# A change to a kernel

A Trainium2 kernel in raw Bass. Each change is traced through the code before it is run; then its result is given, and at the end why.

## The inputs

From the reference program:

~~~python
D_MODEL = 1024
BATCH = 1
SEQ = 256
DEPTH = 2
DEC_BATCH = 8
DEC_SEQ = 4
PAST_LEN = 2048
PAGE_SIZE = 128
N_EVEN = (DEPTH + 1) // 2
N_ODD = DEPTH // 2
H_A = 4
DK_A = D_MODEL // 16
DV_A = D_MODEL // 8
GK_RANK = 16
GATE_NORM = 16.0
GLA_CHUNK = 16
POOL_WINDOWS = (2, 4, 8, 16)
POOL_CH = D_MODEL // 2
POOL_GROUP = POOL_CH // len(POOL_WINDOWS)
POOL_BUF = max(POOL_WINDOWS) - 1
IN_A = 2 * H_A * DK_A + 2 * H_A * DV_A + GK_RANK + POOL_CH
MIX_A = H_A * DV_A + POOL_CH
H_C = 4
DK_C = D_MODEL // H_C
DV_C = 2 * DK_C
RET_CHUNK = 64
IN_C = 2 * H_C * DK_C + 2 * H_C * DV_C
MIX_C = H_C * DV_C
N_EXPERTS = 64
N_GROUPS = 8
TOPK_GROUPS = 4
TOP_K = 8
D_EXPERT = D_MODEL // 4
D_SHARED = D_MODEL // 4
ROUTED_SCALE = 2.5
P_DIM = 256
ALPHA = (2.0 * DEPTH) ** 0.25
BETA = (8.0 * DEPTH) ** -0.25
NORM_EPS = 1e-5
kernel_name = 'gla_pool_retnet_moe_deepnorm_step'
F32 = jnp.float32
~~~

The reference program's inputs, by name, type and shape:

~~~text
x_prompt: float32 [1, 256, 1024]
x_sample: float32 [8, 4, 1024]
state_gla: float32 [1, 8, 4, 64, 128]
state_pool: float32 [1, 8, 15, 512]
state_ret: float32 [1, 8, 4, 256, 512]
p_prompt: float32 [2, 1, 256, 256]
p_sample: float32 [2, 8, 4, 256]
w_in_a: float32 [1, 1024, 2064]
w_gk2: float32 [1, 16, 256]
b_gk: float32 [1, 256]
g_norm_a: float32 [1, 128]
w_pool: float32 [1, 4, 128, 128]
b_pool: float32 [1, 4, 128]
pool_scale: float32 [1, 512]
w_out_a: float32 [1, 1024, 1024]
w_in_c: float32 [1, 1024, 6144]
w_out_c: float32 [1, 2048, 1024]
ln1_g: float32 [2, 1024]
ln1_b: float32 [2, 1024]
ln2_g: float32 [2, 1024]
ln2_b: float32 [2, 1024]
w_router: float32 [2, 1024, 64]
router_bias: float32 [2, 64]
w_exp_gate: float32 [2, 64, 1024, 256]
w_exp_up: float32 [2, 64, 1024, 256]
w_exp_down: float32 [2, 64, 256, 1024]
w_sh_gate: float32 [2, 1024, 256]
w_sh_up: float32 [2, 1024, 256]
w_sh_down: float32 [2, 256, 1024]
w_ple_gate: float32 [2, 1024, 1024]
w_ple_proj: float32 [2, 256, 1024]
~~~

## The kernel

This version passes the check below. Parts that the changes do not touch are left out, as marked.

~~~python
from contextlib import ExitStack
import numpy as np
import concourse.bass as bass
from concourse import mybir
F32 = mybir.dt.float32
F32R = mybir.dt.float32r
U32 = mybir.dt.uint32
I32 = mybir.dt.int32
ALU = mybir.AluOpType
ACT = mybir.ActivationFunctionType
AX = mybir.AxisListType
P = 128
D = 1024
# ... lines 14 to 17 left out
TS = NSEQ * DSEQ
T = SEQ + TS
CH = [(0, 128), (128, 128), (256, TS)]
ORD = (2, 0, 1)
KC = D // P
DEPTH = 2
H = 4
# ... lines 25 to 33 left out
E = 64
# ... lines 35 to 42 left out
BLK = 64
PAIRS = E // 2
MOE_PANELS = 3 * PAIRS - 1
SLOTS = 6
PW = 4096
# ... lines 48 to 54 stand in the diff
        self.ap, self.size, self.at = ap, size, 0
    def take(self, n):
        a = self.ap[:, self.at:self.at + n]
        self.at += n
        assert self.at <= self.size, (self.at, self.size)
        return a
def constants():
# ... lines 62 to 88 left out
    ds = np.zeros((P, H, TS))
# ... lines 90 to 122 left out
def group_order():
    g = []
    def xt(tag, chunks):
        g.extend((tag, j, q) for j in chunks for q in range(2))
    def out(tag, chunks=range(3)):
        g.extend((tag, j, n) for j in chunks for n in range(2))
# ... lines 129 to 131 left out
    for l in range(DEPTH):
# ... lines 133 to 150 left out
        else:
            for kind, h, i in odd_schedule():
# ... lines 153 to 164 left out
                elif kind == "norm":
                    g.append(("rms", h, i))
                elif kind in ("out", "fold"):
                    g.append((f"out{l}", "fold" if kind == "fold" else h, i))
                else:
                    g.append((kind, h, i))
        if l % 2 == 0:
            out(f"out{l}")
# ... lines 173 to 179 stand in the diff
        out(f"pw{l}", ORD)
        g.extend((f"fold{l}", n) for n in range(2))
        for j in ORD:
            xt(f"xTc{l}", (j,))
            out(f"pg{l}", (j,))
    return g
ODD_GROUPS = ("qkh", "vv", "vstrips", "gg", "ratt", "kT", "kTs", "roT", "roTs", "sn", "sp", "rms", "out1")
def plan_groups():
    at, used, nxt, banks = {}, [0] * 8, 0, 8
    for name in group_order():
# ... lines 190 to 196 stand in the diff
        else:
            banks = 7 if name[0] in ODD_GROUPS else 8
            b = nxt % banks
            nxt += 1
        at[name] = (b, used[b])
        used[b] += 1
# ... lines 203 to 218 left out
def trunk(nc, A, O, C):
    GRP = plan_groups()
    PANELS = plan_panels()
    NUM, n = {}, 0
    for name, _ in PANELS:
# ... lines 224 to 233 left out
    with ExitStack() as ctx:
# ... lines 235 to 237 left out
        def sem(*name):
            key = "_".join(map(str, name))
            if key not in names:
                names[key] = ctx.enter_context(nc.semaphore(key))
            return names[key]
        W = sb("weights", SLOTS * PW)
        Xb = sb("x_tok", 3 * D)
        XTb = sb("x_feat", KC * T)
        LNb = sb("ln_rows", 2 * D)
        CC = sb("const", C[0].shape[1])
        SIDE = sb("side", 2048)
        SMb = sb("small", 480)
        ASZ = 16830
        AR = sb("arena", ASZ)
# ... lines 252 to 257 stand in the diff
        cc = Cut(CC[:, :], C[0].shape[1])
        ident, tri = cc.take(P), cc.take(P)
        iota = cc.take(BLK * 5)
        slotc = cc.take(3)
# ... lines 262 to 269 left out
        rbias = sm.take(E)
# ... lines 271 to 273 left out
        colmax, flagf = sm.take(1), sm.take(1)
        flagi = sm.take(1).bitcast(I32)
# ... lines 276 to 344 left out
        SC, SEL, MK, MR, MSK, CUM = (a.take(3 * E).rearrange("p (j e) -> p j e", j=3) for _ in range(6))
        G8 = a.take(24 * 8).rearrange("p (g k) -> p g k", g=24)
        GS, RK = a.take(24), a.take(24)
        GT8, GE8 = (a.take(192) for _ in range(2))
# ... lines 349 to 359 stand in the diff
        HH = [a.take(DE) for _ in range(2)]
        HT = [a.take(2 * P).rearrange("p (c t) -> p c t", c=2) for _ in range(2)]
        YS = [SIDE[:, D * i:D * i + D] for i in range(2)]
        XGT = [XTb[:, D * i:D * i + D].rearrange("p (c t) -> p c t", c=KC) for i in range(2)]
        a = Cut(AR[:, mark:], ASZ - mark)
        YK = [a.take(TOPK * w).rearrange("p (k n) -> p k n", k=TOPK) for w in (YW, D - YW)]
        YS4 = XTb[:, 0:2 * D].rearrange("p (k n) -> p k n", k=2)
# ... lines 367 to 371 left out
        bank_full = [sem("bank_full", b) for b in range(8)]
        bank_free = [sem("bank_emptied", b) for b in range(8)]
        slot_full = [sem("panel_landed", s) for s in range(SLOTS)]
        phase_end = sem("phase_end")
        def bank(name):
            return PS[:, GRP[name][0], :]
# ... lines 378 to 386 left out
        def full(eng, name):
            b, u = GRP[name]
            eng.wait_ge(bank_full[b], u + 1)
        def emptied(eng, name):
            b, u = GRP[name]
            eng.wait_ge(bank_free[b], u + 1)
# ... lines 393 to 395 left out
        class Steps:
# ... lines 397 to 403 left out
            def run(self, ins):
                ins.then_inc(self.sem, 1)
                self.n += 1
                self.last = (self.sem, self.n)
            def free(self, ins, name):
                b, u = GRP[name]
                ins.then_inc(bank_free[b], 1)
                self.last = (bank_free[b], u + 1)
# ... lines 412 to 418 left out
            def tell(self, ins, s):
                k = self.counts.get(id(s), 0) + 1
                self.counts[id(s)] = k
                ins.then_inc(s, 1)
                self.last = (s, k)
            def phase(self):
                self.phases += 1
                self.after.nop().then_inc(phase_end, 1)
# ... lines 427 to 439 left out
        def tokens(eng, dst, src, s):
            pr, sa = src
            eng.dma_start(dst[:, 0:2, :], pr.rearrange("(j p) n -> p j n", p=P)).then_inc(s, 16)
            eng.dma_start(dst[0:TS, 2, :], sa).then_inc(s, 16)
# ... lines 444 to 447 left out
        def norm_rows(eng, l, k):
            for i, nm in enumerate((f"ln{k}_g", f"ln{k}_b")):
                eng.dma_start(norm_place(l, k)[i], A[nm][l:l + 1, :].broadcast_to([P, D])).then_inc(sem("ln_in", l, k), 16)
        @block.sync
        def _(sp):
            def wait_slot(num):
                if num >= SLOTS:
                    g = LAST[num - SLOTS]
                    if g[0].startswith("moe"):
                        sp.wait_ge(bank_full[g[2]], GRP[(g[0],)][g[2]] + g[1] + 1)
# ... lines 458 to 479 left out
            tokens(sp, X, (A["x_prompt"][0], A["x_sample"].rearrange("b s d -> (b s) d")), sem("x_in"))
            for l in range(DEPTH):
                if l % 2 == 0:
# ... lines 483 to 485 left out
                    sp.dma_start(wglr, wi.rearrange("(p c) n -> p c n", c=KC)[:, :, GCOL:GCOL + RANK]).then_inc(g, 16)
                    sp.dma_start(wgk2[0:RANK, :], A["w_gk2"][0]).then_inc(g, 16)
                    sp.dma_start(bgk, A["b_gk"][0].rearrange("(f p) -> p f", p=P), allow_slow_non_contiguous=True).then_inc(g, 16)
                    panel(("qk",), split_cols(wi, 0))
                    sp.dma_start(CE, C[1]).then_inc(sem("even_table"), 16)
                    sp.dma_start(spl[0:NSEQ * PBUF, :], A["state_pool"][0].rearrange("b t c -> (b t) c")).then_inc(sem("old_inputs"), 16)
                    panel(("v",), split_cols(wi, VCOL))
                    sp.dma_start(gnorm, A["g_norm_a"][0].rearrange("(p o) -> p o", o=1), allow_slow_non_contiguous=True).then_inc(s, 16)
                    sp.dma_start(bpool, A["b_pool"][0].rearrange("g p -> p g"), allow_slow_non_contiguous=True).then_inc(s, 16)
                    sp.dma_start(pscale, A["pool_scale"][0].rearrange("(g p) -> p g", p=P), allow_slow_non_contiguous=True).then_inc(s, 16)
                    sp.dma_start(wpool.rearrange("p (g n) -> p g n", g=4), A["w_pool"][0].rearrange("g c d -> c g d")).then_inc(s, 16)
                    panel(("u",), split_cols(wi, UCOL))
                    for f in range(2):
                        for r in range(2):
                            sp.dma_start(gs0[64 * r:64 * r + 64, f, :, :],
                                         A["state_gla"][0][:, 2 * f + r].rearrange("b k v -> k b v")).then_inc(s, 16)
# ... lines 502 to 517 left out
                base = GRP[(f"moe{l}",)]
                def expert_panel(num, e0, k, dst=None, s=None):
# ... lines 520 to 525 left out
                    for q, (w, e) in enumerate(halves):
                        if isinstance(e, int):
                            src = w[l, e:e + 1]
                        else:
                            src = w[l, bass.ds(e, 1)]
                        c = KC if k < 2 else 2
                        sp.dma_start(dst[:, 2048 * q:2048 * q + 2048],
                                     src.rearrange("o (p c) n -> (o p) (c n)", c=c)).then_inc(s, 16)
                for pr in range(2):
# ... lines 535 to 543 stand in the diff
                def two_pairs(it):
                    for u in range(2):
                        for k in range(3):
                            if isinstance(it, int) and u == 1 and k == 2:
                                continue
                            b = 5 if k == 2 else 2
                            sp.wait_ge(bank_full[b], base[b] + u - 1 + 2 * it)
                            expert_panel(n0 + 3 * u + k, 4 * it + 2 * u, k)
                with sp.Fori(1, PAIRS // 2 - 1) as it:
                    two_pairs(it)
                two_pairs(PAIRS // 2 - 1)
                tp = lambda w: w.rearrange("(f p) n -> p f n", p=P)
                panel((f"dp{l}",), two(tp(A["w_sh_down"][l]), tp(A["w_ple_proj"][l]),
                                       lambda x: x.rearrange("p (f n) -> p f n", f=2)))
                for n in range(2):
# ... lines 559 to 565 stand in the diff
                    with sp.Fori(0, 4) as m:
                        with sp.Fori(0, PAIRS) as pr:
                            sp.wait_ge(sem("ov_y", l), m * PAIRS + pr + 1)
                            for k in range(3):
# ... lines 570 to 576 left out
                    sp.wait_ge(sem("ov_y", l), 4 * PAIRS + 1)
# ... lines 578 to 811 left out
        def _(pe):
            st = Steps(pe, None)
            order = iter(group_order())
            def begin(name):
                assert next(order) == name, name
                b, u = GRP[name]
                if u:
                    pe.wait_ge(bank_free[b], u)
                return PS[:, b, :]
            def end(ins, name):
                b, u = GRP[name]
                ins.then_inc(bank_full[b], 1)
                st.last = (bank_full[b], u + 1)
            def transpose_x(tag, j, ready=None):
# ... lines 826 to 828 left out
                xc = X[0:r, j, :].rearrange("p (m c) -> p c m", c=KC)
# ... lines 830 to 869 left out
            for l in range(DEPTH):
# ... lines 871 to 883 left out
                            tok((f"out{l}", j, n), lambda c: MTE[:, c, o:o + r], lambda c: w[:, c, :], r, 8)
                    fold(f"out{l}")
                st.phase()
# ... lines 887 to 893 stand in the diff
                    for c in range(KC):
                        last = pe.matmul(ps[0:r, E * j:E * j + E], XT[:, c, o:o + r], wr[:, c, :],
                                         start=(c == 0), stop=(c == KC - 1))
                end(last, (f"router{l}",))
                landed(pe, (f"shgu{l}",))
                sg = wp(NUM[(f"shgu{l}",)]).rearrange("p (m c n) -> p m c n", m=2, c=KC)
                def shared(f):
# ... lines 901 to 913 stand in the diff
                        pe.matmul(ps[0:r, E * j:E * j + E], ones[:, 0:r], MSK[:, jj, :], start=(jj == 0), stop=False)
                    last = pe.matmul(ps[0:r, E * j:E * j + E], tri[0:r, 0:r], MSK[0:r, j, :], start=(j == 0), stop=True)
                for f in range(2):
# ... lines 917 to 923 stand in the diff
                n0 = NUM[(f"moe{l}",)]
# ... lines 925 to 932 stand in the diff
                    for c in range(4):
                        for j, (o, r) in enumerate(CH):
# ... lines 935 to 940 stand in the diff
                        for s in range(2):
                            rhs = w[s].rearrange("p (m c n) -> p m c n", m=2, c=KC)[:, :, c, :]
                            last = pe.matmul(ps[64 * s:64 * s + 64, :], XGT[u][:, c, 64 * s:64 * s + 64], rhs,
                                             start=(c == 0), stop=(c == KC - 1))
                    return last
                def turn_hidden(u, ps):
                    hc = HH[u].rearrange("p (m c) -> p c m", c=2)
                    for c in range(2):
                        last = pe.transpose(ps[:, c * P:c * P + P], hc[:, c, :], ident)
                    return last
                def down(u, n, w, ps):
                    wd = w.rearrange("p (s c n) -> p s c n", s=2, c=2)
                    for c in range(2):
                        for s in range(2):
# ... lines 955 to 964 stand in the diff
                for b in range(7):
                    pe.wait_ge(bank_free[b], base[b])
                def two_pairs(it):
# ... lines 968 to 976 stand in the diff
                            n = n0 + 3 * u + k
# ... lines 978 to 985 stand in the diff
                        pe.wait_ge(bank_free[3], base[3] + pr + 1)
                        if isinstance(it, int) and u == 1:
                            wd = LASTW
                            pe.wait_ge(sem("last_down_in"), 32 * (l + 1))
                        else:
                            n = n0 + 3 * u + 2
                            wd = wp(n)
                            pe.wait_ge(slot_full[n % SLOTS], 32 * (n // SLOTS + 1) + 32 * it)
                        for h in range(2):
                            pe.wait_ge(bank_free[4 + h], base[4 + h] + pr)
                            down(u, h, wd, PS[:, 4 + h, :]).then_inc(bank_full[4 + h], 1)
# ... lines 997 to 1008 stand in the diff
                            pe.wait_ge(sem("ov_onehot", l), s + 1)
                            meta(0, pr, PS[:, 6, :]).then_inc(sem("ov_meta", l), 1)
                            rows(0, 0, PS[:, 0, :])
                            rows(0, 1, PS[:, 1, :]).then_inc(sem("ov_rows", l), 1)
                            pe.wait_ge(sem("ov_xgt", l), s + 1)
                            pe.wait_ge(sem("ov_w", l), 96 * s + 96)
                            gate_up(0, last_panels[0:2], PS[:, 2, :]).then_inc(sem("ov_gu", l), 1)
                            pe.wait_ge(sem("ov_hidden", l), s + 1)
                            turn_hidden(0, PS[:, 3, :]).then_inc(sem("ov_hT", l), 1)
                            pe.wait_ge(sem("ov_hTc", l), s + 1)
                            down(0, 0, last_panels[2], PS[:, 4, :])
                            down(0, 1, last_panels[2], PS[:, 5, :]).then_inc(sem("ov_y", l), 1)
                    pe.wait_ge(sem("ov_yc", l), 4 * PAIRS)
# ... lines 1022 to 1051 left out
        def _(act):
# ... lines 1053 to 1061 left out
            def norm_root(l, k, i, j):
                act.wait_ge(sem("variance", l, k), i + 1)
                st.tell(act.activation(rstd[:, j:j + 1], bnag[:, 2 * j + 1:2 * j + 2], ACT.Sqrt, bias=eps), sem("std", l, k))
# ... lines 1065 to 1069 left out
            for l in range(DEPTH):
# ... lines 1071 to 1073 left out
                if l % 2 == 0:
# ... lines 1075 to 1078 left out
                    st.tell(st.after.activation(LB, LB, ACT.Ln, bias=ones[:, 0:1]), sem("log_term"))
                    act.wait_ge(sem("summed"), 1)
                    st.tell(act.activation(EB, LB, ACT.Exp, scale=1.0 / 16), sem("decays"))
                    st.tell(act.activation(EN, LB, ACT.Exp, scale=-1.0 / 16), sem("decays"))
                    act.wait_ge(sem("to_end"), 1)
                    st.tell(act.activation(KDF, KDF, ACT.Exp, scale=1.0 / 16), sem("decays"))
# ... lines 1085 to 1108 left out
                    for name, hs, ts in ((("oT", 0), slice(0, 2), slice(0, SEQ)), (("oT", 1), slice(2, 4), slice(0, SEQ)),
# ... lines 1110 to 1113 left out
                        st.tell(act.activation(SQE[:, hs, ts], ps, ACT.Square), sem("sq"))
# ... lines 1115 to 1125 left out
                else:
                    def one_sequence(h, b):
# ... lines 1128 to 1131 left out
                        st.tell(copy(KDB[b % 2], KH, scale=own_k[:, b:b + 1]), sem("sequence_keys"))
                    act.wait_ge(sem("odd_in"), 16)
                    for kind, h, i in odd_schedule():
# ... lines 1135 to 1165 left out
                        elif kind == "outp":
                            for g in range(2):
# ... lines 1168 to 1171 left out
                                st.tell(act.activation(RSQ[:, 2 * g:2 * g + 2, 0:SEQ], ps, ACT.Square), sem("squares", 0))
                                st.free(copy(ROT[:, 2 * g:2 * g + 2, 0:SEQ], ps), ("roT", h, g))
                        elif kind == "outs":
# ... lines 1175 to 1178 left out
                            st.tell(act.activation(RSQ[:, :, SEQ:T], ps, ACT.Square), sem("squares", 1))
# ... lines 1180 to 1189 left out
                            norm_root(l, 1, h, h)
                if l % 2 == 0:
                    for j in range(3):
                        if j == 2:
# ... lines 1194 to 1204 stand in the diff
                def shared(f):
                    full(act, (f"sh{l}", f))
                    st.free(act.activation(HSf[:, f, :], bank((f"sh{l}", f))[:, 0:T], ACT.Silu), (f"sh{l}", f))
                for f in range(2):
                    shared(f)
                full(act, (f"pT{l}",))
# ... lines 1211 to 1216 left out
                base = GRP[(f"moe{l}",)]
                def rows(u, q, ps):
                    return copy(XGT[u][:, 4 * q:4 * q + 4, :], ps.rearrange("p (c t) -> p c t", c=4))
                for q in range(2):
                    full(act, (f"rows{l}", q))
                    st.free(rows(0, q, bank((f"rows{l}", q))), (f"rows{l}", q))
                def two_pairs(it):
                    for u in range(2):
# ... lines 1225 to 1243 stand in the diff
                        with act.Fori(0, PAIRS) as pr:
                            s = m * PAIRS + pr
                            act.wait_ge(sem("ov_rows", l), s + 1)
                            rows(0, 0, PS[:, 0, :])
                            rows(0, 1, PS[:, 1, :]).then_inc(sem("ov_xgt", l), 1)
                            act.wait_ge(sem("ov_gu", l), s + 1)
                            act.activation(HS[0], PS[:, 2, 0:DE], ACT.Silu).then_inc(sem("ov_silu", l), 1)
                            act.wait_ge(sem("ov_hT", l), s + 1)
                            copy(HT[0], PS[:, 3, 0:256].rearrange("p (c t) -> p c t", c=2)).then_inc(sem("ov_hTc", l), 1)
# ... lines 1253 to 1280 left out
        def even_dve(dve, st, TT, TSc, STT):
# ... lines 1282 to 1286 left out
            st.tell(STT(LB, LX, -1.0, LX, ALU.mult, ALU.max), sem("gate_logits"))
# ... lines 1288 to 1293 left out
            for f in range(2):
                st.after
                ins = dve.tensor_tensor_scan(LB[:, f, :], keep, LX[:, f, :], 0.0, ALU.mult, ALU.add)
                if f:
                    st.tell(ins, sem("summed"))
# ... lines 1299 to 1301 left out
            for f in range(2):
                for k, (o, n, c) in enumerate(((0, SEQ, CA), (SEQ, TS, DSEQ))):
# ... lines 1304 to 1306 left out
                    if f and k:
                        st.tell(ins, sem("to_end"))
# ... lines 1309 to 1351 left out
            st.after.nop().then_inc(sem("states"), 1)
# ... lines 1353 to 1382 left out
            for j, (o, r) in enumerate(CH):
# ... lines 1384 to 1389 left out
                st.tell(TT(mix, mix, att, ALU.mult), sem("mixed"))
        def odd_dve(dve, st, TT, TSc, STT, norm, residual):
            gam = [1.0 - 2.0 ** (-5.0 - h) for h in range(H)]
            dve.wait_ge(sem("odd_in"), 16)
            for kind, h, i in odd_schedule():
                if kind == "qkh" and i % 2:
# ... lines 1396 to 1410 left out
                    st.tell(TT(RQ[:, 2 * m + 1, :], RT[:, 0, :], RT[:, 1, :], ALU.add), sem("roped"))
                elif kind == "scores":
                    st.after
                    for e in range(2):
                        ins = dve.tensor_copy(KS4[:, e], RQ[:, 2 + e, SEQ:T].unsqueeze(1).broadcast_to([P, 4, TS]))
                        if e:
                            st.tell(ins, sem("sample_keys"))
# ... lines 1418 to 1428 left out
                    for e in range(2):
                        ins = TT(QM[:, e], RT[:, e, 0:TS].unsqueeze(1).broadcast_to([P, NSEQ, TS]), own_q, ALU.mult)
                        if e:
                            st.tell(ins, sem("sample_queries"))
# ... lines 1433 to 1441 left out
                    st.tell(TT(KH[64:128, :], KSC[64:128, :], KH[64:128, :], ALU.subtract), sem("keys_split"))
# ... lines 1443 to 1447 left out
                    st.tell(TT(V4[96:128, :], v[96:128, :], V4[96:128, :], ALU.subtract), sem("values_split"))
# ... lines 1449 to 1464 left out
                elif kind == "fold" or kind == "out" and h < 2:
                    residual(1, h, i)
                    if i:
                        norm(1, 1, h, h, sem("x_mid", 1))
        def experts_dve(dve, st, TT, TSc, STT, l, x_half, norm):
            R3 = [P, 3, E]
            x_half(f"xTb{l}", range(3))
            st.run(dve.memset(MSK, 0.0))
            st.run(dve.memset(POS, -1.0))
# ... lines 1474 to 1481 stand in the diff
            for g in range(24):
                st.run(dve.max(G8[:, g, :], sel8[:, g, :]))
            st.after
            st.run(TT(GS, G8[:, :, 0], G8[:, :, 1], ALU.add))
# ... lines 1486 to 1508 left out
            st.after
            for j in range(3):
                st.run(dve.match_replace(MR[:, j, :], T8[:, j, :], MK[:, j, :], -2 * BIG))
# ... lines 1512 to 1518 stand in the diff
            st.after
            st.run(TSc(DEN, DEN, 1e-20, None, ALU.add))
            st.after
            st.run(dve.reciprocal(DEN, DEN))
            st.after
            for j in range(3):
                st.run(TSc(TAB[:, j, 0:E, 1], MR[:, j, :], DEN[:, j:j + 1], ROUTED, ALU.mult, ALU.mult))
            for j in range(3):
                st.run(dve.tensor_tensor_scan(SEL[:, j, :], ones[:, 0:E], MSK[:, j, :], 0.0, ALU.mult, ALU.add))
# ... lines 1528 to 1533 stand in the diff
                st.free(TT(HSf[:, f, :], HSf[:, f, :], bank((f"sh{l}", 2 + f))[:, 0:T], ALU.mult), (f"sh{l}", 2 + f))
            shared(0)
            full(dve, (f"cum{l}",))
            ps = bank((f"cum{l}",))
            st.run(STT(CUM[:, 0:2, :], ps[:, 0:2 * E].rearrange("p (j e) -> p j e", j=2), 1.0, MSK[:, 0:2, :], ALU.add, ALU.mult))
            st.run(STT(CUM[0:TS, 2, :], ps[0:TS, 2 * E:3 * E], 1.0, MSK[0:TS, 2, :], ALU.add, ALU.mult))
            st.free(dve.tensor_copy(PT[:, :, SEQ:T], ps[:, 256:256 + 2 * TS].rearrange("p (f t) -> p f t", f=2)), (f"cum{l}",))
            st.after
# ... lines 1542 to 1548 stand in the diff
                for j in range(3):
                    last = TT(OH[u][:, j], it_.unsqueeze(1).broadcast_to([P, 2, BLK]),
# ... lines 1551 to 1563 stand in the diff
            st.after
            onehot(0, 0, 0).then_inc(sem("onehot", l), 1)
# ... lines 1566 to 1601 stand in the diff
                dve.wait_ge(sem("scattered", l, 1), 16 * (PAIRS // 2))
                with dve.Fori(0, 4) as m:
                    with dve.Fori(0, PAIRS) as pr:
                        s = m * PAIRS + pr
                        onehot(0, pr, m * BLK + BLK).then_inc(sem("ov_onehot", l), 1)
                        dve.wait_ge(sem("ov_meta", l), s + 1)
                        meta(0, PS[:, 6, :]).then_inc(sem("ov_metac", l), 1)
# ... lines 1609 to 1611 left out
                        slot_rows(0).then_inc(sem("ov_lists", l), 1)
# ... lines 1613 to 1617 left out
                        dve.tensor_copy(YS[0][:, 512:1024], PS[:, 5, :]).then_inc(sem("ov_yc", l), 1)
# ... lines 1619 to 1628 left out
            def summed(i):
                j = ORD[i]
                r = CH[j][1]
                if i == 0:
                    dve.wait_ge(sem("y_samples"), 32 * (l + 1))
                    st.tell(TT(YS4[:, 0, :], YS4[:, 0, :], YS4[:, 1, :], ALU.add), sem("y_samples_summed"))
# ... lines 1635 to 1649 left out
            def gate(i):
                j = ORD[i]
                r = CH[j][1]
                for n in range(2):
# ... lines 1654 to 1658 left out
                    st.tell(TT(x, x, SG[n][0:r, :], ALU.add), sem("gated", l))
                st.after
                st.tell(dve.nop(), sem("x_out", l))
# ... lines 1662 to 1668 left out
        def _(dve):
            st = Steps(dve, sem("dve_steps"))
            TT, TSc, STT = dve.tensor_tensor, dve.tensor_scalar, dve.scalar_tensor_tensor
# ... lines 1672 to 1682 left out
            def norm(l, k, i, j, done, half=None):
# ... lines 1684 to 1690 left out
                st.tell(dve.bn_aggr(bnag[0:r, 2 * j:2 * j + 2], bnst[0:r, :]), sem("variance", l, k))
# ... lines 1692 to 1704 left out
            for l in range(DEPTH):
# ... lines 1706 to 1710 left out
                if l % 2 == 0:
                    for j in range(3):
                        for n in range(2):
                            residual(l, j, n)
                        norm(l, 1, j, j, sem("x_mid", l))
# ... lines 1716 to 1718 left out
        def even_pool(pool, st, store):
# ... lines 1720 to 1722 left out
            st.tell(pool.memset(QI, 0.0), sem("queries_zeroed"))
# ... lines 1724 to 1730 left out
            for g, w in enumerate(WINDOWS):
                for kind in range(2):
# ... lines 1733 to 1758 left out
                    ins = pool.tensor_tensor(dst, win, ext[:, :, PBUF:ln], ALU.subtract)
                    if kind:
                        st.tell(ins, sem("pool_d"))
# ... lines 1762 to 1777 left out
        def odd_pool(pool, st, store):
            def rows(x):
                return x.rearrange("(p e) v -> p e v", e=2)
            def load(k):
                h, i = k // (NSEQ + 1), k % (NSEQ + 1)
                if i:
                    pool.dma_start(S0[k % NS0], rows(A["state_ret"][0, i - 1, h])).then_inc(sem("s0_in", k % NS0), 16)
# ... lines 1785 to 1787 left out
            for k in range(n):
# ... lines 1789 to 1791 left out
                store(rows(O["ret_sample"][0, i - 1, h] if i else O["ret_prompt"][0, 0, h]), S0[k % NS0],
                      sem("s0_out", k % NS0))
                if k and k - 1 + NS0 < n:
                    slot_left(pool, k - 1 + NS0)
                    load(k - 1 + NS0)
            for i in range(NS0):
# ... lines 1798 to 1821 stand in the diff
                with pool.Fori(0, 4) as m:
                    with pool.Fori(0, PAIRS) as pr:
                        s = m * PAIRS + pr
# ... lines 1825 to 1828 left out
                        pool.sem_inc(sem("ov_rows_left", l), 1)
            pool.nop().then_inc(sem("all_scattered", l), 1)
            st.last = None
            for i, j in enumerate(ORD[1:]):
# ... lines 1833 to 1840 left out
                st.tell(pool.tensor_tensor(X[0:r, j, YW:D], F[0:r, j, YW:D], y[:, 0, :], ALU.add), sem("y_summed", l, 1))
        @block.gpsimd
        def _(pool):
# ... lines 1844 to 1849 left out
            st.after.nop().then_inc(sem("ones_set"), 1)
# ... lines 1851 to 1853 left out
            for l in range(DEPTH):
# ... lines 1855 to 1860 left out
                if l == DEPTH - 1:
                    for i, j in enumerate(ORD):
# ... lines 1863 to 1865 left out
                        store(dst, X[0:r, j, :], sem("stored"))
# ... lines 1867 to 1877 left out
def kernel(**inputs):
# ... lines 1879 to 1889 left out
    for i, a in enumerate(constants()):
        arrays[f"table_{i}"] = a
        tables.append(nc.dram_tensor(f"table_{i}", a.shape, F32, kind="ExternalInput").ap())
# ... lines 1893 to 1896 left out
~~~

## The check

Each version is built for the chip and then run in the instruction-level simulator with its race detector on. The run must end, and the outputs must be finite and agree with the reference within bounds. A version can fail by a data race, a semaphore race, a deadlock, NaN or inf, wrong values, a read of memory that it has not written, or a refusal by the build. The simulator fills memory that was never written with NaN and refuses most reads of bytes that still belong to an earlier tile.

## Change 1, to the kernel above

~~~diff
--- before.py
+++ after.py
@@ -48,7 +48,8 @@
 FAR = 4096.0
 BIG = 1e30
 YW = 704
-EP = E + 4
+EP = E + 8
+LOOP_USES = {0: PAIRS - 1, 1: PAIRS - 1, 6: PAIRS - 2}
 QCOL, KCOL, VCOL, RCOL, GCOL, UCOL = 0, 256, 512, 1024, 1536, 1552
 class Cut:
     def __init__(self, ap, size):
@@ -173,7 +174,8 @@
         xt(f"xTb{l}", range(3))
         g.append((f"router{l}",))
         g.extend((f"sh{l}", f) for f in (0, 2, 1))
-        g.extend(((f"pT{l}",), (f"cum{l}",), (f"sh{l}", 3), (f"flag{l}",), (f"lists{l}",)))
+        g.extend(((f"pT{l}",), (f"cum{l}",), (f"sh{l}", 3), (f"flag{l}",), (f"lists{l}", 0)))
+        g.append((f"lists{l}", 1))
         g.extend((f"rows{l}", q) for q in range(2))
         g.append((f"moe{l}",))
         out(f"shd{l}", ORD)
@@ -190,7 +192,7 @@
         if name[0].startswith("moe"):
             at[name] = list(used)
             for b in range(7):
-                used[b] += PAIRS
+                used[b] += LOOP_USES.get(b, PAIRS)
             continue
         if name[0] == "o4":
             b = 7
@@ -252,6 +254,7 @@
         SPLIT = sb("split", 1024, F32R)
         PS = ctx.enter_context(nc.psum_tensor("ps", [P, 8, 512], F32))
         yd = nc.dram_tensor("y_slots", (TOPK * T, D), F32, kind="Internal").ap()
+        xd = nc.dram_tensor("x_rows", (T, D), F32, kind="Internal").ap()
         X = Xb[:, :].rearrange("p (j n) -> p j n", j=3)
         XT = XTb[:, :].rearrange("p (c t) -> p c t", c=KC)
         LN = LNb[:, :].rearrange("p (k n) -> p k n", k=2)
@@ -349,11 +352,13 @@
         T8 = a.take(24).rearrange("p (j k) -> p j k", j=3)
         DEN = a.take(3)
         POS = a.take(3 * EP).rearrange("p (j e) -> p j e", j=3)
-        TAB = a.take(3 * EP * 2).rearrange("p (j e k) -> p j e k", j=3, e=EP)
+        TAB = a.take(3 * EP * 3).rearrange("p (j e k) -> p j e k", j=3, e=EP)
         OH = [a.take(3 * P).rearrange("p (j a k) -> p j a k", j=3, a=2) for _ in range(2)]
-        META = [a.take(4) for _ in range(2)]
+        META = [a.take(6) for _ in range(2)]
         GATE = [a.take(1) for _ in range(2)]
         SI = [a.take(1).bitcast(U32) for _ in range(2)]
+        GI = [a.take(1).bitcast(U32) for _ in range(2)]
+        XG = [a.take(D) for _ in range(2)]
         PIN = a.take(3 * PD).rearrange("p (j n) -> p j n", j=3)
         WR = a.take(KC * E)
         HS = [a.take(DE) for _ in range(2)]
@@ -535,9 +540,9 @@
                     for k in range(3):
                         if NUM[(f"shgu{l}",)] + (4 if l % 2 == 0 else 2) == n0 + 3 * pr + k:
                             sp.wait_ge(phase_end, 4 * (2 * l + 1))
-                            sp.dma_start(WR, A["w_router"][l].rearrange("(p c) n -> p (c n)", c=KC)).then_inc(sem("router_in", l), 16)
-                            sp.dma_start(rbias, A["router_bias"][l:l + 1, :].broadcast_to([P, E])).then_inc(sem("rbias_in", l), 16)
-                            tokens(sp, PIN, (A["p_prompt"][l, 0], A["p_sample"][l].rearrange("b s d -> (b s) d")), sem("p_in", l))
+                            sp.dma_start(WR, A["w_router"][l].rearrange("(p c) n -> p (c n)", c=KC)).then_inc(sem("router_in"), 16)
+                            sp.dma_start(rbias, A["router_bias"][l:l + 1, :].broadcast_to([P, E])).then_inc(sem("rbias_in"), 16)
+                            tokens(sp, PIN, (A["p_prompt"][l, 0], A["p_sample"][l].rearrange("b s d -> (b s) d")), sem("p_in"))
                         wait_slot(n0 + 3 * pr + k)
                         expert_panel(n0 + 3 * pr + k, 2 * pr, k)
                 expert_panel(None, E - 2, 2, LASTW, sem("last_down_in"))
@@ -559,7 +564,7 @@
                     panel((f"pg{l}", n), split_cols(A["w_ple_gate"][l], 512 * n))
                 for b in (2, 5):
                     sp.wait_ge(bank_full[b], base[b] + PAIRS)
-                sp.wait_ge(sem("flag_ready", l), 1)
+                sp.wait_ge(sem("flag_ready"), l + 1)
                 go = sp.value_load(flagi[0:1, 0:1], min_val=0, max_val=1)
                 with sp.If(go > 0):
                     sp.sem_inc(sem("ov_y", l), 1)
@@ -887,7 +892,7 @@
                 for j in range(3):
                     transpose_x(f"xTb{l}", j, (sem("x_mid", l), j + 1))
                 have_xt(f"xTb{l}")
-                pe.wait_ge(sem("router_in", l), 16)
+                pe.wait_ge(sem("router_in"), 16 * (l + 1))
                 ps = begin((f"router{l}",))
                 wr = WR.rearrange("p (c n) -> p c n", c=KC)
                 for j, (o, r) in enumerate(CH):
@@ -901,13 +906,13 @@
                     feat((f"sh{l}", f), lambda c: sg[:, f // 2, c, P * (f % 2):P * (f % 2) + P])
                 for f in (0, 2, 1):
                     shared(f)
-                pe.wait_ge(sem("p_in", l), 32)
+                pe.wait_ge(sem("p_in"), 32 * (l + 1))
                 ps = begin((f"pT{l}",))
                 for f in range(2):
                     for j in range(2):
                         last = pe.transpose(ps[:, P * (2 * f + j):P * (2 * f + j) + P], PIN[:, j, P * f:P * f + P], ident)
                 end(last, (f"pT{l}",))
-                pe.wait_ge(sem("chosen", l), 1)
+                pe.wait_ge(sem("chosen"), l + 1)
                 ps = begin((f"cum{l}",))
                 for j, (o, r) in enumerate(CH):
                     for jj in range(j):
@@ -917,7 +922,7 @@
                     last = pe.transpose(ps[:, 256 + TS * f:256 + TS * f + TS], PIN[0:TS, 2, P * f:P * f + P], ident[0:TS, 0:TS])
                 end(last, (f"cum{l}",))
                 shared(3)
-                pe.wait_ge(sem("colmax", l), 1)
+                pe.wait_ge(sem("colmax"), l + 1)
                 ps = begin((f"flag{l}",))
                 end(pe.transpose(ps[0:1, 0:P], colmax, ident), (f"flag{l}",))
                 base = GRP[(f"moe{l}",)]
@@ -925,8 +930,8 @@
                 def meta(u, pr, ps):
                     for j, (o, r) in enumerate(CH):
                         tb = TAB[0:r, j].rearrange("p e k -> p (e k)")
-                        rhs = tb[:, 4 * pr:4 * pr + 4] if isinstance(pr, int) else tb[:, bass.ds(4 * pr, 4)]
-                        last = pe.matmul(ps[:, 0:4], OH[u][0:r, j].rearrange("p a k -> p (a k)"), rhs,
+                        rhs = tb[:, 6 * pr:6 * pr + 6] if isinstance(pr, int) else tb[:, bass.ds(6 * pr, 6)]
+                        last = pe.matmul(ps[:, 0:6], OH[u][0:r, j].rearrange("p a k -> p (a k)"), rhs,
                                          start=(j == 0), stop=(j == 2))
                     return last
                 def rows(u, q, ps):
@@ -935,6 +940,11 @@
                             xc = X[0:r, j, :].rearrange("p (m c) -> p c m", c=KC)
                             last = pe.matmul(ps[:, c * P:c * P + P], xc[:, 4 * q + c, :],
                                              OH[u][0:r, j].rearrange("p a k -> p (a k)"), start=(j == 0), stop=(j == 2))
+                    return last
+                def turn_rows(u, q, ps):
+                    xc = XG[u].rearrange("p (m c) -> p c m", c=KC)
+                    for c in range(4):
+                        last = pe.transpose(ps[:, c * P:c * P + P], xc[:, 4 * q + c, :], ident)
                     return last
                 def gate_up(u, w, ps):
                     for c in range(KC):
@@ -955,10 +965,12 @@
                             last = pe.matmul(ps[64 * s:64 * s + 64, :], HT[u][:, c, 64 * s:64 * s + 64],
                                              wd[:, s, c, 512 * n:512 * n + 512], start=(c == 0), stop=(c == 1))
                     return last
-                pe.wait_ge(sem("onehot", l), 1)
-                end(meta(0, 0, begin((f"lists{l}",))), (f"lists{l}",))
+                for k in range(2):
+                    pe.wait_ge(sem("onehot", l), k + 1)
+                    end(meta(k, k, begin((f"lists{l}", k))), (f"lists{l}", k))
+                pe.wait_ge(sem("gathered", 0), 8 * PAIRS * l + 16)
                 for q in range(2):
-                    end(rows(0, q, begin((f"rows{l}", q))), (f"rows{l}", q))
+                    end(turn_rows(0, q, begin((f"rows{l}", q))), (f"rows{l}", q))
                 assert next(order) == (f"moe{l}",)
                 for q in range(2):
                     emptied(pe, (f"rows{l}", q))
@@ -968,9 +980,6 @@
                     for u in range(2):
                         v = 1 - u
                         pr = 2 * it + u
-                        pe.wait_ge(sem("onehot", l), pr + 2)
-                        pe.wait_ge(bank_free[6], base[6] + pr)
-                        meta(v, pr + 1, PS[:, 6, :]).then_inc(bank_full[6], 1)
                         for q in range(2):
                             pe.wait_ge(bank_free[q], base[q] + pr)
                         for k in range(2):
@@ -978,8 +987,15 @@
                             pe.wait_ge(slot_full[n % SLOTS], 32 * (n // SLOTS + 1) + 32 * it)
                         pe.wait_ge(bank_free[2], base[2] + pr)
                         gate_up(u, [wp(n0 + 3 * u), wp(n0 + 3 * u + 1)], PS[:, 2, :]).then_inc(bank_full[2], 1)
-                        for q in range(2):
-                            rows(v, q, PS[:, q, :]).then_inc(bank_full[q], 1)
+                        tail = isinstance(it, int)
+                        if not (tail and u):
+                            pe.wait_ge(sem("gathered", v), 8 * PAIRS * l + 16 + 16 * (it + u))
+                            for q in range(2):
+                                turn_rows(v, q, PS[:, q, :]).then_inc(bank_full[q], 1)
+                        if not tail:
+                            pe.wait_ge(sem("onehot", l), pr + 3)
+                            pe.wait_ge(bank_free[6], base[6] + pr)
+                            meta(u, pr + 2, PS[:, 6, :]).then_inc(bank_full[6], 1)
                         pe.wait_ge(bank_free[2], base[2] + pr + 1)
                         pe.wait_ge(bank_free[3], base[3] + pr)
                         turn_hidden(u, PS[:, 3, :]).then_inc(bank_full[3], 1)
@@ -997,12 +1013,12 @@
                 with pe.Fori(0, PAIRS // 2 - 1) as it:
                     two_pairs(it)
                 two_pairs(PAIRS // 2 - 1)
-                pe.wait_ge(sem("flag_ready", l), 1)
+                pe.wait_ge(sem("flag_ready"), l + 1)
                 last_panels = [wp(n0 + MOE_PANELS - 3 + k) for k in range(3)]
                 go = pe.value_load(flagi[0:1, 0:1], min_val=0, max_val=1)
                 with pe.If(go > 0):
                     for b in range(7):
-                        pe.wait_ge(bank_free[b], base[b] + PAIRS)
+                        pe.wait_ge(bank_free[b], base[b] + LOOP_USES.get(b, PAIRS))
                     with pe.Fori(0, 4) as m:
                         with pe.Fori(0, PAIRS) as pr:
                             s = m * PAIRS + pr
@@ -1194,11 +1210,13 @@
                             keep_strips(f"out{l}")
                         norm_root(l, 1, j, j)
                 st.phase()
-                act.wait_ge(sem("x_mid", l), 3)
+                for j, (o, r) in enumerate(CH):
+                    act.wait_ge(sem("x_mid", l), j + 1)
+                    act.dma_start(xd[o:o + r, :], X[0:r, j, :]).then_inc(sem("x_rows"), 16)
                 norm_rows(act, l, 2)
                 x_half(f"xTb{l}", range(3))
                 full(act, (f"router{l}",))
-                act.wait_ge(sem("scores_cleared", l), 1)
+                act.wait_ge(sem("scores_cleared"), l + 1)
                 ps = bank((f"router{l}",))
                 st.run(act.activation(SC[:, 0:2, :], ps[:, 0:2 * E].rearrange("p (j e) -> p j e", j=2), ACT.Sigmoid))
                 st.free(act.activation(SC[0:TS, 2, :], ps[0:TS, 2 * E:3 * E], ACT.Sigmoid), (f"router{l}",))
@@ -1225,19 +1243,21 @@
                         pr = 2 * it + u
                         act.wait_ge(bank_full[2], base[2] + pr + 1)
                         act.activation(HS[u], PS[:, 2, 0:DE], ACT.Silu).then_inc(sem("silu", l), 1)
-                        for q in range(2):
-                            act.wait_ge(bank_full[q], base[q] + pr + 1)
-                            rows(1 - u, q, PS[:, q, :]).then_inc(bank_free[q], 1)
+                        if not (isinstance(it, int) and it and u):
+                            for q in range(2):
+                                act.wait_ge(bank_full[q], base[q] + pr + 1)
+                                rows(1 - u, q, PS[:, q, :]).then_inc(bank_free[q], 1)
                         act.wait_ge(bank_full[3], base[3] + pr + 1)
                         copy(HT[u], PS[:, 3, 0:256].rearrange("p (c t) -> p c t", c=2)).then_inc(bank_free[3], 1)
                         act.wait_ge(bank_full[5], base[5] + pr + 1)
-                        if not isinstance(it, int):
+                        if not (isinstance(it, int) and it == 0):
                             act.wait_ge(sem("scattered", l, u), 16 * it)
                         copy(YS[u][:, 512:1024], PS[:, 5, :]).then_inc(bank_free[5], 1)
                 two_pairs(0)
-                with act.Fori(1, PAIRS // 2) as it:
+                with act.Fori(1, PAIRS // 2 - 1) as it:
                     two_pairs(it)
-                act.wait_ge(sem("flag_ready", l), 1)
+                two_pairs(PAIRS // 2 - 1)
+                act.wait_ge(sem("flag_ready"), l + 1)
                 go = act.value_load(flagi[0:1, 0:1], min_val=0, max_val=1)
                 with act.If(go > 0):
                     with act.Fori(0, 4) as m:
@@ -1474,8 +1494,8 @@
             st.run(dve.memset(TAB, 0.0))
             st.after
             emptied(dve, (f"router{l}",))
-            dve.wait_ge(sem("rbias_in", l), 16)
-            dve.wait_ge(sem("scores_cleared", l), 1)
+            dve.wait_ge(sem("rbias_in"), 16 * (l + 1))
+            dve.wait_ge(sem("scores_cleared"), l + 1)
             st.run(TT(SEL, SC, rbias.unsqueeze(1).broadcast_to(R3), ALU.add))
             sel8 = SEL.rearrange("p j (g k) -> p (j g) k", g=EG)
             st.after
@@ -1512,7 +1532,7 @@
             st.after
             st.run(TSc(MSK[:, 0:2, :], MR[:, 0:2, :], -1.5 * BIG, None, ALU.is_lt))
             st.run(TSc(MSK[0:TS, 2, :], MR[0:TS, 2, :], -1.5 * BIG, None, ALU.is_lt))
-            st.after.nop().then_inc(sem("chosen", l), 1)
+            st.after.nop().then_inc(sem("chosen"), 1)
             st.run(TT(MR, SC, MSK, ALU.mult))
             st.after
             st.run(dve.tensor_reduce(DEN, MR, AX.X, ALU.add))
@@ -1528,6 +1548,7 @@
             st.after
             for j in range(3):
                 st.run(TSc(TAB[:, j, 0:E, 0], SEL[:, j, :], float(T), slotc[:, j:j + 1], ALU.mult, ALU.add))
+                st.run(TSc(TAB[:, j, 0:E, 2], SEL[:, j, :], 0.0, slotc[:, j:j + 1], ALU.mult, ALU.add))
             def shared(f):
                 full(dve, (f"sh{l}", 2 + f))
                 emptied(dve, (f"sh{l}", f))
@@ -1542,7 +1563,7 @@
             st.run(TSc(POS[:, 0:2, 0:E], CUM[:, 0:2, :], -1.0, None, ALU.add))
             st.run(TSc(POS[0:TS, 2, 0:E], CUM[0:TS, 2, :], -1.0, None, ALU.add))
             st.after
-            st.tell(dve.tensor_reduce(colmax, POS, AX.XY, ALU.max), sem("colmax", l))
+            st.tell(dve.tensor_reduce(colmax, POS, AX.XY, ALU.max), sem("colmax"))
             def onehot(u, pr, off):
                 pos = POS[:, :, 2 * pr:2 * pr + 2] if isinstance(pr, int) else POS[:, :, bass.ds(2 * pr, 2)]
                 it_ = iota[:, 0:BLK] if isinstance(off, int) else iota[:, bass.ds(off, BLK)]
@@ -1551,13 +1572,16 @@
                               pos[:, j].unsqueeze(2).broadcast_to([P, 2, BLK]), ALU.is_equal)
                 return last
             def meta(u, ps):
-                return dve.tensor_copy(META[u], ps[:, 0:4])
+                return dve.tensor_copy(META[u], ps[:, 0:6])
+            def gather_rows(u, ps):
+                TSc(GI[u][0:64, :], ps[0:64, 2:3], FAR + T, None, ALU.add)
+                return TSc(GI[u][64:128, :], ps[64:128, 5:6], FAR + T, None, ALU.add)
             def gates(u):
                 dve.tensor_copy(GATE[u][0:64, :], META[u][0:64, 1:2])
-                return dve.tensor_copy(GATE[u][64:128, :], META[u][64:128, 3:4])
+                return dve.tensor_copy(GATE[u][64:128, :], META[u][64:128, 4:5])
             def slot_rows(u):
                 TSc(SI[u][0:64, :], META[u][0:64, 0:1], FAR, None, ALU.add)
-                return TSc(SI[u][64:128, :], META[u][64:128, 2:3], FAR, None, ALU.add)
+                return TSc(SI[u][64:128, :], META[u][64:128, 3:4], FAR, None, ALU.add)
             def hidden(u):
                 return STT(HH[u], HS[u], GATE[u], PS[:, 2, DE:2 * DE], ALU.mult, ALU.mult)
             base = GRP[(f"moe{l}",)]
@@ -1566,36 +1590,46 @@
             full(dve, (f"flag{l}",))
             st.free(dve.tensor_reduce(flagf[0:1, :], bank((f"flag{l}",))[0:1, 0:P], AX.X, ALU.max), (f"flag{l}",))
             st.after
-            st.tell(TSc(flagi[0:1, :], flagf[0:1, :], BLK - 0.5, None, ALU.is_gt), sem("flag_ready", l))
-            full(dve, (f"lists{l}",))
-            st.free(meta(0, bank((f"lists{l}",))), (f"lists{l}",))
+            st.tell(TSc(flagi[0:1, :], flagf[0:1, :], BLK - 0.5, None, ALU.is_gt), sem("flag_ready"))
+            onehot(1, 1, 0).then_inc(sem("onehot", l), 1)
+            for k in range(2):
+                full(dve, (f"lists{l}", k))
+                gather_rows(k, bank((f"lists{l}", k))).then_inc(sem("gather_rows"), 1)
+                st.free(meta(k, bank((f"lists{l}", k))), (f"lists{l}", k))
             st.after
             gates(0)
-            onehot(1, 1, 0).then_inc(sem("onehot", l), 1)
+            dve.wait_ge(bank_full[GRP[(f"lists{l}", 0)][0]], GRP[(f"lists{l}", 0)][1] + 1)
+            onehot(0, 2, 0).then_inc(sem("onehot", l), 1)
             shared(1)
             def two_pairs(it):
                 for u in range(2):
                     v = 1 - u
                     pr = 2 * it + u
-                    dve.wait_ge(bank_full[6], base[6] + pr + 1)
-                    dve.wait_ge(bank_free[4], base[4] + pr)
-                    meta(v, PS[:, 6, :]).then_inc(bank_free[6], 1)
-                    dve.wait_ge(bank_free[6], base[6] + pr + 1)
-                    gates(v).then_inc(sem("gates", l), 1)
-                    onehot(u, pr + 2, 0).then_inc(sem("onehot", l), 1)
+                    head, tail = (isinstance(it, int) and it == k for k in (0, PAIRS // 2 - 1))
+                    if not (tail and u):
+                        dve.wait_ge(bank_free[4], base[4] + pr)
+                        gates(v).then_inc(sem("gates", l), 1)
                     dve.wait_ge(bank_full[2], base[2] + pr + 1)
                     dve.wait_ge(sem("silu", l), pr + 1)
                     dve.wait_ge(sem("gates", l), pr + 1)
                     hidden(u).then_inc(bank_free[2], 1)
-                    if not isinstance(it, int):
+                    if not head:
                         dve.wait_ge(sem("scattered", l, u), 16 * it)
                     slot_rows(u).then_inc(sem("slot_rows", l), 1)
+                    if not tail:
+                        dve.wait_ge(bank_full[6], base[6] + pr + 1)
+                        dve.wait_ge(sem("gathered", u), 8 * PAIRS * l + 16 * it + 16)
+                        gather_rows(u, PS[:, 6, :]).then_inc(sem("gather_rows"), 1)
+                        dve.wait_ge(sem("slot_rows", l), pr + 1)
+                        meta(u, PS[:, 6, :]).then_inc(bank_free[6], 1)
+                        onehot(v, pr + 3, 0).then_inc(sem("onehot", l), 1)
                     dve.wait_ge(bank_full[4], base[4] + pr + 1)
                     dve.tensor_copy(YS[u][:, 0:512], PS[:, 4, :]).then_inc(bank_free[4], 1)
             two_pairs(0)
-            with dve.Fori(1, PAIRS // 2) as it:
+            with dve.Fori(1, PAIRS // 2 - 1) as it:
                 two_pairs(it)
-            dve.wait_ge(sem("flag_ready", l), 1)
+            two_pairs(PAIRS // 2 - 1)
+            dve.wait_ge(sem("flag_ready"), l + 1)
             go = dve.value_load(flagi[0:1, 0:1], min_val=0, max_val=1)
             with dve.If(go > 0):
                 dve.wait_ge(sem("scattered", l, 0), 16 * (PAIRS // 2))
@@ -1798,24 +1832,44 @@
                 pool.wait_ge(sem("s0_out", i), 16 * ((n - i + NS0 - 1) // NS0))
         def experts_pool(pool, st, store, l):
             st.run(pool.memset(SC[:, 2, :], 0.0))
-            st.after.nop().then_inc(sem("scores_cleared", l), 1)
+            st.after.nop().then_inc(sem("scores_cleared"), 1)
             st.last = None
             base = GRP[(f"moe{l}",)]
+            for u in range(2):
+                st.run(pool.memset(XG[u], 0.0))
             last_slot = pool.to_reg(TOPK * T - 1)
+            last_row = pool.to_reg(T - 1)
+            def gather(u, s):
+                pool.sem_inc(sem("scatters_begun"))
+                pool.indirect_dma_start(XG[u], None, xd, bass.IndirectOffsetOnAxis(ap=GI[u], axis=0),
+                                        bounds_check=last_row, oob_is_err=False).then_inc(s, 16)
             def scatter(u, s):
                 pool.sem_inc(sem("scatters_begun"))
                 pool.indirect_dma_start(yd, bass.IndirectOffsetOnAxis(ap=SI[u], axis=0), YS[u], None,
                                         bounds_check=last_slot, oob_is_err=False).then_inc(s, 16)
-            with pool.Fori(0, PAIRS // 2) as it:
+            pool.wait_ge(sem("x_rows"), 48 * (l + 1))
+            st.after
+            for u in range(2):
+                pool.wait_ge(sem("gather_rows"), PAIRS * l + u + 1)
+                gather(u, sem("gathered", u))
+            def two_pairs(it):
                 for u in range(2):
                     pr = 2 * it + u
+                    if not isinstance(it, int):
+                        for q in range(2):
+                            pool.wait_ge(bank_full[q], base[q] + pr)
+                        pool.wait_ge(sem("gather_rows"), PAIRS * l + pr + 3)
+                        gather(u, sem("gathered", u))
                     pool.wait_ge(sem("slot_rows", l), pr + 1)
                     for b in (4, 5):
                         pool.wait_ge(bank_free[b], base[b] + pr + 1)
                     scatter(u, sem("scattered", l, u))
+            with pool.Fori(0, PAIRS // 2 - 1) as it:
+                two_pairs(it)
+            two_pairs(PAIRS // 2 - 1)
             for u in range(2):
                 pool.wait_ge(sem("scattered", l, u), 16 * (PAIRS // 2))
-            pool.wait_ge(sem("flag_ready", l), 1)
+            pool.wait_ge(sem("flag_ready"), l + 1)
             go = pool.value_load(flagi[0:1, 0:1], min_val=0, max_val=1)
             with pool.If(go > 0):
                 pool.sem_inc(sem("ov_rows_left", l), 1)
~~~

### Trace

1. The diff, in order.
- EP goes from E+4 to E+8. LOOP_USES gives banks 0 and 1 31 loop uses and bank 6 30, through `used[b] += LOOP_USES.get(b, PAIRS)`.
- The single group `lists` becomes `("lists", 0)` and `("lists", 1)`.
- A DRAM tensor `xd` (T x D) is new. TAB holds 3 words per entry, META is 6 wide, and GI and XG are new.
- Per-layer semaphores `router_in`, `rbias_in`, `p_in`, `chosen`, `colmax`, `flag_ready` and `scores_cleared` become shared, with targets scaled by l+1.
- PE: `meta` reads 6 columns. `turn_rows` replaces the row matmuls in the main loop. `meta` moves behind them and runs for pair pr+2.
- ACT: three DMAs write X to `xd`. The last pair's row copies are skipped, and the last trip is peeled.
- DVE: `gather_rows` is new. `gates(v)` is conditional, the meta block moves, and the last trip is peeled.
- Pool: XG memsets and `gather` are new, and the last trip is peeled.

2. Bank counts. PE `turn_rows` runs under `if not (tail and u)`. PAIRS = 32, and PE's peeled trip is it = 15, the only integer one. That gives 31 uses, pr = 0..30, which matches LOOP_USES[0] and [1]. ACT skips under `isinstance(it, int) and it and u`. At it = 0 this is false, and at it = 15, u = 1 it skips, so there are 31 copies. `meta` runs under `not tail`, 30 times, which matches bank 6. DVE frees bank 6 under its own `not tail`, also 30 times.

3. Do the gather counts close? `gathered[u]` gets one increment of 16 before the loop and one for each it = 0..14, so 256 a layer, equal to `8 * PAIRS`. PE at pr = 0 waits `gathered[1]` >= 256l+16, at pr = 1 `gathered[0]` >= 256l+32, and at pr = 30 (it = 15, u = 0) `gathered[1]` >= 256l+256. Each is reached. `gather_rows` gets 2 + 30 = 32 increments; Pool waits for 32l+pr+3, at most 32l+32. Closed.

4. Can a gather overwrite XG[u] while PE still transposes it? Pair pr is transposed at trip pr-1 (pair 0 before the loop). Pool waits `gather_rows` >= 32l+pr+3, which DVE gives only after `bank_full[6]` >= base+pr+1. PE raises that from a meta behind those transposes, and the skill page on TensorE says matmuls complete in program order. XG is safe. GI[u] is rewritten only after `dve.wait_ge(sem("gathered", u), 8 * PAIRS * l + 16 * it + 16)`, the full count for the preceding gather on that buffer.

5. One-hot counts. Pairs 0, 1 and 2 are built before the loop, then pr+3 in trips 0..29, for 33 in all. PE waits pr+3, at most 32 at pr = 29. OH[v] takes pair pr+3 only after bank 6 is full with pair pr+2, and the meta of pair pr+1, which read OH[v], is earlier on PE. The last build names pair 32, POS columns 64 and 65, inside EP = 72.

6. META and GATE. The removed `dve.wait_ge(bank_free[6], base[6] + pr + 1)` stood between meta and `gates(v)`. Now `dve.wait_ge(bank_free[4], base[4] + pr)` precedes `gates(v)`. Its increment comes from the YS copy of trip pr-1, issued behind that trip's meta on the strict-FIFO Vector queue. At pr = 0 the earlier `st.after` covers META[1]. `hidden` of trip pr-1, the reader of GATE[v], is also in front of that copy.

7. Indices and data. Column 2 of TAB is `SEL * 0 + slotc`, and `gather_rows` adds FAR + T, the same convention as `slot_rows` less the k·T part. An empty slot sums to 0 and gives FAR + T = 4096 + T, above `T - 1`, so it is skipped with `oob_is_err=False`. XG was zeroed first, so skipped rows are finite. META columns 3 and 4 are the second expert's slot and gate, matching a stride of 3. The lines that fill `slotc` are left out.

8. `xd`. The three ACT DMAs each follow `x_mid` >= j+1, and Pool waits `x_rows` >= 48(l+1), the full total of all three. No gather can read an unwritten row. X itself stays readable for the overflow `rows`.

9. Arena. TAB grows by 240 words, POS by 12, META by 4, GI by 2 and XG by 2048, about 2306 words against an unchanged ASZ of 16830. The other takes are left out, so the total cannot be formed.

10. The `gates` semaphore, trip by trip on DVE. The increment is
`if not (tail and u): ... gates(v).then_inc(sem("gates", l), 1)`
and the wait, outside that condition, is
`dve.wait_ge(sem("gates", l), pr + 1)`.
Trip pr = 0: one increment, waits for 1. Trip pr = 15: sixteen, waits for 16. Trip pr = 30 (it = 15, u = 0): `tail and u` is 0, so increment 31, waits for 31. Trip pr = 31 (it = 15, u = 1): `tail` is true since `it == PAIRS // 2 - 1`, so no increment, yet the wait asks for 32.

11. Does another increment supply the 32nd? `gates(0)` before the loop carries no `then_inc`. The diff prints the whole stretch from that call to the end of the loop, with no other increment of `gates`. The overflow block comes after this wait on the same DVE queue, so it cannot help. The name carries l, so layer 0 starts at zero. Previously `gates(v)` ran in all 32 trips, which is why pr+1 was reachable.

12. Consequence. DVE stops before `hidden(1)` of pair 31. `bank_free[2]` never reaches base+32, so PE stops at `pe.wait_ge(bank_free[2], base[2] + pr + 1)`. Banks 3, 4 and 5 for that pair are never filled, and ACT and Pool wait too. This needs no particular timing or data.

13. Weighing. Gather, one-hot and bank counts close; the arena sum is the only open build-time risk. The wait for 32 `gates` increments against 31 is certain on every schedule, in layer 0. The forecast is a deadlock in the last pair of the expert loop.

Verdict before the run: it deadlocks (chance of passing: 3 in 100).

### Result

The version deadlocked.

~~~text
DeadlockException: Deadlock detected!
simulate(): machine quiescent with 10 timeline(s) still parked — deadlock:
  The program has branches, so an instruction said to be still to come may never run.
  Core 0: DVE is stuck at I-4901 (TensorScalarPtr, kernel.py:1586): gates_0 (Sem235) is 31 and must be >= 32. Everything found on this core that adds to it has run; DVE I-4888 (TensorCopy, kernel.py:1581) is the last in program order.
  Core 0: SP is stuck at I-189 (EventSemaphore, just before kernel.py:568): bank_full_5 (Sem105) is 41 and must be >= 42. PE I-1436 (Matmult, kernel.py:965) would add 1, but comes 11 instructions after I-1422, where PE is stuck; 37 more instructions would add to it.
  Core 0: PL is stuck at I-6247 (EventSemaphore, just before kernel.py:1848): slot_rows_0 (Sem236) is 31 and must be >= 32. DVE I-4904 (TensorScalarPtr, kernel.py:1584) would add 1, but comes 2 instructions after I-4901, where DVE is stuck.
  Core 0: PE is stuck at I-1422 (EventSemaphore, just before kernel.py:959): bank_emptied_2 (Sem110) is 41 and must be >= 42. DVE I-4901 (TensorScalarPtr, kernel.py:1586) would add 1, but DVE is stuck at it; 39 more instructions would add to it.
~~~

## Trying a fix

Steps 10 to 12 found this. DVE's park at `gates_0` 31 against 32 is `hidden(1)` of pair 31, behind the unconditional wait. PE's `bank_emptied_2` and Pool's `slot_rows_0` follow from it. Count 31, already awaited in trip 30, covers GATE[1], so the last trip needs no wait.

~~~diff
--- before.py
+++ after.py
@@ -1612,5 +1612,6 @@
                     dve.wait_ge(bank_full[2], base[2] + pr + 1)
                     dve.wait_ge(sem("silu", l), pr + 1)
-                    dve.wait_ge(sem("gates", l), pr + 1)
+                    if not (tail and u):
+                        dve.wait_ge(sem("gates", l), pr + 1)
                     hidden(u).then_inc(bank_free[2], 1)
                     if not head:
~~~

Wait and increment now share one condition: 31 of each per layer, and the last `hidden(1)` reads a gate whose increment DVE awaited one trip earlier. The other loop counts close at 31, 30 and 32 uses. The arena total evidently fits, since the run reached the last pair. What remains is a fault behind the deadlock: any left-out uses of `scatters_begun`, the overflow block, or the second layer's shared counts. None shows in print, so passing is likely. Chance of passing: 86 in 100.

The patched version passed the check.

The run confirms that the loop now ends and that the outputs agree; the patched version was not run on a chip. The patch cures the fault: it drops a wait that adds no order, since DVE has already met count 31, and gives up no overlap or part of the change. Running `gates(v)` unconditionally again would also close the count, at the price of an unused gate build. The forecast's doubt about left-out uses of `scatters_begun` was a guess.

## Why change 1 failed

The deciding rule, from the code and the message: a wait for a count can be met only if that many increments are issued on a path that does not itself stand behind the wait. Before the change, each trip issued its `gates(v)` increment ahead of its own wait, the last trip included. A chip would hang too, since the Trainium skill's page on debugging hangs names an unsatisfiable semaphore wait as a hang's cause (not run).

The trace in hindsight. The forecast was right. Step 10 decided the case, and step 11 rightly found no further increment. Of the stalls in step 12 the message names those of DVE, PE and Pool; it also names SP, which the step left out.

The arena doubt of step 9 is settled: the failing version already built and ran to the last pair. Step 7 rested on the left-out fill of `slotc`, and the patched version's outputs agree with the reference.

To carry over. When a pipelined loop skips its last production and a pre-loop call makes the first item, recount increments against the final wait's target, and check whether the pre-loop call increments the same semaphore.
